# A change to a kernel

A Trainium2 kernel in raw Bass. Each change is traced through the code before it is run; then its result is given, and at the end why.

## The inputs

From the reference program:

~~~python
D_MODEL = 1024
BATCH = 1
SEQ = 256
DEPTH = 2
GRID_W = 64
CTX_LEN = 256
ROPE_THETA = 10000.0
NORM_EPS = 1e-6
NEG_INF = -1e30
BLOCK = 128
WINDOW = 128
A_HEADS = 8
A_KV_HEADS = 2
A_HEAD_DIM = 64
B_HEADS = 4
B_QK_DIM = 64
B_V_DIM = 2 * B_QK_DIM
A_Q_W = A_HEADS * A_HEAD_DIM
A_KV_W = A_KV_HEADS * A_HEAD_DIM
B_QK_W = B_HEADS * 2 * B_QK_DIM
B_V_W = B_HEADS * B_V_DIM
AB_Q_W = A_Q_W + B_QK_W
AB_IN_W = AB_Q_W + 2 * A_KV_W + B_QK_W + B_V_W
AB_OUT_W = A_Q_W + B_V_W
C_HEADS = 16
C_Q_LORA = 384
C_KV_LORA = 256
C_NOPE = 64
C_ROPE = 32
C_V = 64
C_IN_W = C_Q_LORA + C_KV_LORA + C_ROPE
C_OUT_W = C_HEADS * C_V
FFN_HIDDEN = ((8 * D_MODEL + 3 * 256 - 1) // (3 * 256)) * 256
N_EVEN = (DEPTH + 1) // 2
N_ODD = DEPTH // 2
F32 = jnp.float32
DEPTH_2 = 1
HGRN_HEADS = 4
HGRN_DK = 128
HGRN_DV = 128
HGRN_WIDTH = HGRN_HEADS * HGRN_DK
HGRN_CHUNK = 64
SGU_GROUPS = 4
SGU_CHUNK = 128
SGU_WIDTH = 512
SGU_GROUP_DIM = SGU_WIDTH // SGU_GROUPS
N_EXPERTS = 16
EXPERT_FF = 2048
def setup_inputs(seed=0):
    out = dict(first_inputs(seed))
    for name, value in second_inputs(seed + 1).items():
        if name != "x":
            out[name + "_2"] = value
    return out
def setup_inputs(seed=0):
    import zlib
    import numpy as np
    out = dict(_drawn_inputs(seed))
    spreads = {}
    factors = {'ab_sink': 8.0,
     'diff_lambda': 2.82,
     'diff_subln_g': 2.972,
     'mla_q_norm_g': 8.0,
     'mla_kv_norm_g': 3.647,
     'ctx_2': 6.524,
     'c_ctx_2': 8.0,
     'ada_b_2': 2.875,
     'norm_mix_w_2': 3.489,
     'norm_ffn_w_2': 3.742,
     'hgrn_lb_logits_2': 8.0,
     'hgrn_norm_w_2': 8.0,
     'sgu_norm_w_2': 6.056,
     'sgu_b_2': 6.521}
    for name, (base, spread) in spreads.items():
        noise = np.random.default_rng([zlib.crc32(name.encode()), seed]).standard_normal(out[name].shape)
        drawn = base * np.exp(spread * noise) if base else spread * noise
        out[name] = jnp.asarray(drawn.astype(out[name].dtype))
    for name, factor in factors.items():
        out[name] = (out[name] * factor).astype(out[name].dtype)
    return out
~~~

## The kernel

This version passes the check below. Parts that the changes do not touch are left out, as marked.

~~~python
import math
from contextlib import ExitStack
import concourse.bass as bass
import numpy as np
from concourse import mybir
ALU = mybir.AluOpType
ACT = mybir.ActivationFunctionType
F32 = mybir.dt.float32
U8 = mybir.dt.uint8
AX_X = mybir.AxisListType.X
P = 128
D = 1024
KD = D // P
# ... lines 14 to 20 stand in the diff
NEG = -1e30
WINDOW = 128
AH, AKV, DH = 8, 2, 64
BH, BV = 4, 128
FFN = ((8 * D + 3 * 256 - 1) // (3 * 256)) * 256
KF = FFN // P
# ... lines 27 to 32 left out
NE, EF, CAP = 16, 2048, 32
LEVELS = [64, 32, 16, 8, 4, 2, 1]
SLOTS = 6
SLOT = 4096
BANKS = 8
# ... lines 38 to 56 left out
def tables():
# ... lines 58 to 63 left out
    def rope(dim):
# ... lines 65 to 67 left out
        row = (t // GRID_W).astype(np.float32)[:, None] * inv
# ... lines 69 to 72 left out
        for half in (0, 2 * q):
# ... lines 74 to 113 left out
class Signal:
    def __init__(self, sem):
        self.sem, self.planned = sem, 0
    def plan(self, n):
        base = self.planned
        self.planned += n
        return base
def build(nc, A, tab_f, tab_m, vrows, out):
    es = ExitStack()
    with es:
        def sb(name, shape, dt=F32):
            return es.enter_context(nc.sbuf_tensor(name, shape, dt))
        def sem(name):
            return es.enter_context(nc.semaphore(name))
        ring = sb("ring", [P, SLOTS, SLOT])
        X = sb("X", [P, KD, T2])
# ... lines 130 to 134 left out
        MOD = sb("MOD", [P, 3, 48, 2])
        AMP = sb("AMP", [P, 3, 2, KD, 2])
        GATE = sb("GATE", [P, 2, 2, KD, 2])
        RS = sb("RS", [P, T2])
        SC = sb("SC", [P, KD, 2, 32])
# ... lines 140 to 142 left out
        LB = sb("LB", [P, 6, 8])
        SGS = sb("SGS", [P, 16])
        RTR = sb("RTR", [P, 72])
        ps = es.enter_context(nc.psum_tensor("ps", [P, BANKS, 512], F32))
# ... lines 147 to 149 left out
        def vec(name, i=0, n=1):
            return VEC[:, VT[name] + i:VT[name] + i + n]
        ident, ones = ft("ident"), ft("ones")
        def ar(off, *dims):
            n = int(np.prod(dims))
            a = AR[:, off:off + n]
            if len(dims) == 1:
                return a
            names = "abc"[:len(dims)]
            return a.rearrange(f"p ({' '.join(names)}) -> p {' '.join(names)}", **dict(zip(names, dims)))
        small_loaded = sem("small_loaded")
        slot_loaded = [sem(f"slot_loaded{i}") for i in range(SLOTS)]
        weights_used = sem("weights_used")
        bank_full = [sem(f"bank_full{i}") for i in range(BANKS)]
# ... lines 164 to 192 left out
        squares_ready = [Signal(sem(f"squares_ready_{n}")) for n in ("x", "ctx")]
        folded = [Signal(sem(f"folded_{n}")) for n in ("x", "ctx")]
        rstd_ready = [Signal(sem(f"rstd_ready_{n}")) for n in ("x", "ctx")]
        scaled_ready = [Signal(sem(f"scaled_ready_{n}")) for n in ("x", "ctx")]
# ... lines 197 to 202 stand in the diff
        probs_ready = Signal(sem("probs_ready"))
        o_ready = Signal(sem("o_ready"))
        lat_ready = Signal(sem("lat_ready"))
        logf_ready = Signal(sem("logf_ready"))
        jobs, job_at = [], {}
        def job(label, *dmas):
            job_at[label] = len(jobs)
            jobs.append(dmas)
        def rows(w, r0, r1, c0, c1):
            k, n = (r1 - r0) // P, c1 - c0
            return (lambda s: ring[:, s, 0:k * n].rearrange("p (k n) -> p k n", k=k),
                    w[r0:r1, c0:c1].rearrange("(k p) n -> p k n", p=P))
        def runs(w, r0, r1):
# ... lines 216 to 226 stand in the diff
                def dst(half):
# ... lines 228 to 235 stand in the diff
        def ab_out_jobs(name, which):
            for i in which:
                job((name, i), rows(A["ab_w_out"][0], 0, D, i * 512, (i + 1) * 512))
        ada_jobs(0, range(4))
        ab_in_job(0)
        ab_in_job(1)
        ada_jobs(0, range(4, 6))
# ... lines 243 to 253 stand in the diff
        job("mla_q", rows(mw, 0, D, 0, QL))
        job("mla_kv", rows(mw, 0, D, QL, QL + KVL + ROPE))
# ... lines 256 to 262 stand in the diff
        for i in range(11):
            c = [512, 1024, 1536, 0, 2048, 2560, 3072, 3584, 4096, 4608, 5120][i]
            job(("in2", i), rows(A["w_in_2"][0], 0, D, c, c + 512))
        job("branch_a", rows(A["w_branch_a_2"][0], 0, 512, 0, D))
        job("branch_b", rows(A["w_branch_b_2"][0], 0, 512, 0, D))
        for i in range(2):
            job(("out2", i), rows(A["w_out_2"][0], 0, D, i * 512, (i + 1) * 512))
        for e in range(NE):
            for i in range(8):
                w = A[("expert_w_gate_2", "expert_w_up_2")[i // 4]][0, e]
# ... lines 273 to 276 left out
        loaded_at = []
# ... lines 278 to 282 left out
        def take(pe, key, fixed=False):
            b = BANKS - 1 if fixed else sum(n for n in takes[:TURN]) % TURN
            use = takes[b]
            takes[b] += 1
            place[key] = (b, use + 1)
            if use:
                pe.wait_ge(bank_free[b], use)
            return b
        def mm(out_, lhsT, rhs, start, stop, full=None):
            m = nc.tensor.matmul(out_, lhsT=lhsT, rhs=rhs, start=start, stop=stop)
            if full is not None:
                m.then_inc(bank_full[full], 1)
            elif owed[0]:
                m.then_inc(weights_used, 1)
                owed[0] -= 1
            return m
        def weights(pe, label):
            j = job_at[label]
            pe.wait_ge(slot_loaded[j % SLOTS], loaded_at[j])
            return ring[:, j % SLOTS, :]
        def used():
            owed[0] += 1
            assert owed[0] == 1
        def full_of(eng, key):
            b, use = place[key]
            eng.wait_ge(bank_full[b], use)
            return b
        def freed(eng, key):
            b, use = place[key]
            eng.wait_ge(bank_free[b], use)
        def pe_dense(pe, key, w, col, H_, T, K=KD, M=P, pre=None):
            b = take(pe, key)
            for k in range(K):
                if pre is not None:
                    pre.ready(pe, k)
                mm(ps[0:M, b, 0:T], w[:, k, col:col + M], H_[:, k, 0:T], k == 0, k == K - 1,
                   b if k == K - 1 else None)
        class Chain:
            def __init__(self, eng, own):
                self.eng, self.own, self.n = eng, own, 0
            def step(self, ins):
                self.n += 1
                ins.then_inc(self.own, 1)
                self.eng.wait_ge(self.own, self.n)
            def mark(self, ins, sig, value):
                s = sig.sem if isinstance(sig, Signal) else sig
                ins.then_inc(s, 1)
                self.eng.wait_ge(s, value)
            def free(self, ins, key):
                b, use = place[key]
                ins.then_inc(bank_free[b], 1)
                self.eng.wait_ge(bank_free[b], use)
        V = nc.vector
        S = nc.scalar
# ... lines 337 to 342 left out
        def pe_vectors(pe):
            pe.wait_ge(small_loaded, SMALL)
            for i in range(3):
                b = take(pe, ("vec", i))
                nc.tensor.transpose(ps[:, b, 0:P], VROW[:, i, :], ident).then_inc(bank_full[b], 1)
        def dve_vectors(c):
# ... lines 349 to 351 left out
                c.free(V.tensor_copy(VEC[:, i * P:(i + 1) * P], ps[:, b, 0:P]), ("vec", i))
            V.tensor_scalar(LAM[:, 4:5], vec("subln"), 1.0 - LAM_INIT, None, ALU.mult).then_inc(vec_ready, 1)
        def act_cond(c):
            c.eng.wait_ge(vec_ready, 1)
            for i, n in enumerate(("c", "c_ctx", "c_2", "c_ctx_2")):
                ins = S.activation(SC[:, :, i // 2, i % 2], vec(n, 0, 8), ACT.Silu)
                if i < 3:
                    c.step(ins)
            ins.then_inc(cond_ready, 1)
            smooth_table()
        def dve_small(c):
# ... lines 363 to 367 left out
            lo = [LB[:, i, :].rearrange("p (d h) -> p d h", d=2) for i in range(6)]
# ... lines 369 to 376 left out
        def dve_lam(c):
# ... lines 378 to 380 left out
            c.step(V.tensor_tensor(LB[:, 3, :], LB[:, 1, :], LB[:, 2, :], ALU.add))
            c.step(V.reciprocal(LB[:, 4, :], LB[:, 3, :]))
# ... lines 383 to 390 stand in the diff
                take(pe, ("ada", l, g), fixed=True)
            b = place[("ada", l, g)][0]
            w = weights(pe, ("ada", l, n)).rearrange("p (k n) -> p k n", k=2)
            for kk in range(2):
                k = 2 * i + kk
                for j in range(4):
                    mm(ps[32 * j:32 * j + 32, b, :], SC[:, k, l // 2, :], w[:, kk, j * 512:(j + 1) * 512],
                       k == 0, k == 7, b if k == 7 and j == 3 else None)
            used()
        def pe_ada_turn(pe, l, g):
# ... lines 401 to 433 stand in the diff
                pe_ada_job(pe, 0, n)
            pe_ada_turn(pe, 0, 0)
        def dve_adaln0(c):
# ... lines 437 to 452 stand in the diff
                b = take(pe, (name, n))
                for a in range(2):
                    for t in range(2):
                        m = nc.tensor.transpose(ps[:, b, a * TX + t * P:a * TX + (t + 1) * P],
                                                stage[:, t0 + t, (2 * n + a) * P:(2 * n + a + 1) * P], ident)
                m.then_inc(bank_full[b], 1)
        def dve_load(c, name, half):
            for n in range(4):
                b = full_of(c.eng, (name, n))
                c.free(V.tensor_copy(X[:, 2 * n:2 * n + 2, HALF[half]], ps[:, b, :].rearrange("p (a t) -> p a t", a=2)),
# ... lines 463 to 472 left out
        class Pre:
# ... lines 474 to 487 left out
            def act_shift(self, c):
                for k in range(KD):
                    c.eng.wait_ge(scaled_ready[self.half].sem, self.sc + k + 1)
                    c.mark(S.activation(H[:, k, self.t], H[:, k, self.t], ACT.Identity,
                                        bias=MOD[:, self.l, 24 * self.w + k, self.half:self.half + 1]),
# ... lines 493 to 518 left out
        class Post:
            def __init__(self, name, l, w, half, Y, acc):
                self.name, self.l, self.w, self.half, self.t, self.Y = name, l, w, half, HALF[half], Y
                self.ACC, self.SQ = ar(acc, TX), (ar(acc + TX, TX), ar(acc + 2 * TX, TX))
                self.sq = squares_ready[half].plan(KD)
                self.fold = folded[half].plan(KD - 1)
                self.rs = rstd_ready[half].plan(1)
                self.x = x_ready[half].plan(KD)
            def act_chunk(self, c, k):
                b = full_of(c.eng, (self.name, k))
                if k >= 3:
                    c.eng.wait_ge(folded[self.half].sem, self.fold + k - 2)
                c.mark(S.activation(self.SQ[(k - 1) % 2] if k else self.ACC, ps[:, b, 0:TX], ACT.Square),
                       squares_ready[self.half], self.sq + k + 1)
                c.free(S.activation(self.Y(k), ps[:, b, 0:TX], ACT.Copy,
                                    scale=GATE[:, self.l, self.w, k, self.half:self.half + 1]), (self.name, k))
            def act_rs(self, c):
                act_rstd(c, ("sum", self.name), rstd_ready[self.half], self.rs, D, TX, RS[:, self.t])
            def pe(self, pe):
                b = take(pe, ("sum", self.name))
                pe.wait_ge(folded[self.half].sem, self.fold + KD - 1)
                mm(ps[:, b, 0:TX], ones, self.ACC, True, True, b)
            def dve_chunk(self, c, k):
                if k:
                    c.eng.wait_ge(squares_ready[self.half].sem, self.sq + k + 1)
                    c.mark(V.tensor_tensor(self.ACC, self.ACC, self.SQ[(k - 1) % 2], ALU.add), folded[self.half],
                           self.fold + k)
            def dve_add(self, c, k):
                if k == 0:
                    c.eng.wait_ge(rstd_ready[self.half].sem, self.rs + 1)
                freed(c.eng, (self.name, k))
                c.step(V.tensor_tensor(self.Y(k), self.Y(k), RS[:, self.t], ALU.mult))
                c.mark(V.tensor_tensor(X[:, k, self.t], X[:, k, self.t], self.Y(k), ALU.add), x_ready[self.half],
                       self.x + k + 1)
        def act_norms(c, post, pre):
            post.act_rs(c)
            pre.act(c, lambda e, k: e.wait_ge(x_ready[post.half].sem, post.x + k + 1))
# ... lines 556 to 562 left out
        PR = ar(12288, 2, 2, 512)
        PT = ar(14336, 2, 4, P)
# ... lines 565 to 568 left out
        class Attention:
# ... lines 570 to 578 left out
            def pe(self, pe):
                n = len(self.units)
                given = 0
                for i, u in enumerate(self.units):
# ... lines 583 to 590 left out
                    m.then_inc(bank_full[b], 1)
# ... lines 592 to 601 left out
            def dve_stats(self, c, i):
# ... lines 603 to 610 left out
                if u.sink is not None:
                    c.step(V.tensor_scalar(st[:, 0:1], st[:, 0:1], u.scale, u.sink, ALU.mult, ALU.max))
                    ins = V.tensor_scalar(st[:, 2:3], st[:, 0:1], -1.0, None, ALU.mult)
                else:
                    ins = V.tensor_scalar(st[:, 2:2 + n], st[:, 0:n], -u.scale, None, ALU.mult)
# ... lines 616 to 628 left out
            def act(self, c):
# ... lines 630 to 632 left out
                for i, u in enumerate(self.units):
# ... lines 634 to 636 left out
                    dst = PT[:, i % 2, 0:u.nk // P, :].rearrange("p a b -> p (a b)")
# ... lines 638 to 641 left out
            def dve_probs(self, c, i):
# ... lines 643 to 651 left out
                ins = V.tensor_scalar(p0, p0, st[:, 3:4], None, ALU.mult)
                if n == 2:
                    c.step(ins)
                    c.step(V.tensor_tensor(st[:, 4:5], st[:, 4:5], LAM[:, 6:7], ALU.mult))
                    ins = V.scalar_tensor_tensor(out=p0, in0=PR[:, i % 2, 1, 0:u.nk], scalar=st[:, 4:5], in1=p0,
# ... lines 657 to 673 left out
                    self.dve_beside(c, i)
                self.dve_out(c, n - 1)
        HID = ar(0, KF, T2)
# ... lines 677 to 685 stand in the diff
                        if pre is not None and g + j == 0:
                            pre.ready(pe, k)
                        mm(ps[:, b, j * TX:(j + 1) * TX], w[:, k, g * 256 + j * P:g * 256 + (j + 1) * P],
                           H[:, k, HALF[s]], k == 0, k == KD - 1, b if j and k == KD - 1 else None)
            if s == 0:
                used()
        def act_w13(c, l, i, s, n, prior):
            b = full_of(c.eng, ("g", l, i, s))
            if prior is not None:
                freed(c.eng, ("u", l) + prior)
            c.free(S.activation(TG[:, n % 2, :], ps[:, b, :], ACT.Silu), ("g", l, i, s))
        def dve_w13(c, l, i, s, n):
            freed(c.eng, ("g", l, i, s))
            b = full_of(c.eng, ("u", l, i, s))
# ... lines 700 to 710 stand in the diff
        FFN0 = []
        for i in range(NW + KD + LAG):
            if i >= LAG:
                FFN0.append((0, i - LAG))
            if i < NW + KD:
                FFN0.append((1, i))
# ... lines 717 to 726 stand in the diff
                    pre0f[0].pe(pe)
                if (s, i) == (0, NW + KD - LAG):
                    post0f[1].pe(pe)
                if (s, i) == (0, NW + KD - LAG + 1):
                    pre1a[1].pe(pe)
        def act_ffn0(c):
            for s, i in FFN0:
                if i < NW:
# ... lines 735 to 738 left out
                else:
                    post0f[s].act_chunk(c, i - NW)
                if (s, i) == (1, NW + KD - 1):
                    act_norms(c, post0f[1], pre1a[1])
            post0f[0].act_rs(c)
            pre1a[0].act_squares(c, lambda e, k: e.wait_ge(x_ready[0].sem, post0f[0].x + k + 1))
# ... lines 745 to 764 stand in the diff
                    pre2a[1].pe(pe)
        def act_ffn1(c):
            for i in range(NW):
                act_w13(c, 1, i, 0, i, (i - 2, 0) if i >= 2 else None)
            smooth_table()
            for n in range(KD):
                post1f.act_chunk(c, n)
                if n == 1:
                    pre2a[1].act_squares(c, lambda e, k: freed(e, ("ctx2", k // 2)))
                if n == 4:
                    pre2a[1].act_rs(c)
# ... lines 776 to 784 stand in the diff
                    for k in range(1, KD):
                        pre2a[1].dve_fold(c, k)
                if n == 4:
                    pre2a[1].dve_scale(c)
        QK = ar(0, 14, T2)
# ... lines 790 to 847 left out
        def dve_item(c, s, n):
            if ITEMS[n][0] == "qk" and ITEMS[n][3] == 4:
                b = full_of(c.eng, ("qk", s, 4))
                for g in range(2):
                    for h in range(2):
                        ins = V.tensor_copy(QK[64 * h:64 * h + 64, 4 + g, HALF[s]], ps[64 * g:64 * g + 64, b, 0:TX])
# ... lines 854 to 876 left out
        def dve_rope(c, i, dst, key, tmp, cos, sin, rows=P):
# ... lines 878 to 940 left out
        def dve_beside_ctx(c, i):
            if i in AB_BESIDE:
                dve_item(c, 0, AB_BESIDE[i])
            if i in (15, 20):
                dve_ada_rows(c, 0, 1 if i == 15 else 2)
            if i in (17, 22):
                dve_ada_turned(c, 0, 1 if i == 17 else 2)
            if i == 22:
# ... lines 949 to 955 stand in the diff
                    pe.wait_ge(o_ready.sem, sub_o[1] + BH)
                    for qc in (2, 3):
                        freed(pe, ("o", ("a", AH - 1, qc)))
                pe_out_chunk(pe, "yc", "ab_out_ctx", n, lambda k: H[:, k, TX:T2])
            pe_subln_beside(pe, 0, i)
        def act_beside_x(c, i):
            if i % 2 and i < 16:
# ... lines 963 to 969 stand in the diff
        def pe_ab_out(pe):
            pe.wait_ge(o_ready.sem, sub_o[0] + BH)
            for qc in range(2):
                freed(pe, ("o", ("a", AH - 1, qc)))
            for n in range(KD):
                pe_out_chunk(pe, "y0", "ab_out", n, lambda k: H[:, k, 0:TX])
                if n == 0:
                    post0a[1].pe(pe)
# ... lines 978 to 1103 left out
        mla_units = []
# ... lines 1105 to 1113 left out
        BC = [ar(7168, HH, T2), ar(9216, HH, T2)]
        E_, QE, KE = ar(11264, HH, TX), ar(12288, HH, TX), ar(13312, HH, TX)
# ... lines 1116 to 1138 left out
        def act_hgrn_in(c):
# ... lines 1140 to 1154 left out
            for d in range(2):
# ... lines 1156 to 1158 left out
                for h in range(HH):
                    end = BC[d][:, h, T2 - 1:T2] if d == 0 else BC[d][:, h, TX:TX + 1]
                    ins = S.activation(E_[:, h, :], BC[d][:, h, TX:T2], ACT.Exp, scale=-1.0, bias=end)
                    c.mark(ins, left_ready, 4 * d + h + 1)
        def dve_hgrn_in(c):
# ... lines 1164 to 1170 left out
            for d in range(2):
                for h in range(HH):
                    c.eng.wait_ge(logf_ready.sem, 4 * d + h + 1)
                    c.step(V.tensor_scalar(FG[d][:, h, :], FG[d][:, h, :], -1.0, 1.0, ALU.mult, ALU.add))
                    for half in range(2):
# ... lines 1176 to 1178 left out
                        ins = V.tensor_tensor_scan(v, one, v, 0.0, ALU.mult, ALU.add)
                        (c.mark(ins, sums_ready, 4 * d + h + 1) if half else c.step(ins))
            for d in range(2):
# ... lines 1182 to 1185 left out
                for t in range(2):
                    b = full_of(c.eng, ("kwt", d, t))
                    dst = BC[d][:, :, TX + t * P:TX + (t + 1) * P]
# ... lines 1189 to 1191 left out
        def pe_hgrn_state(pe):
            for d in range(2):
                pe.wait_ge(kw_ready, d + 1)
                for t in range(2):
# ... lines 1196 to 1198 left out
                    m.then_inc(bank_full[b], 1)
# ... lines 1200 to 1242 left out
        def act_hgrn_scores(c):
            def raw_copies(n):
                for name, j, _, dst in beside(n):
                    b = full_of(c.eng, (name, j))
                    src = ps[:, b, 0:TX] if name != "sv" else ps[:, b, :].rearrange("p (a t) -> p a t", a=2)
# ... lines 1248 to 1254 left out
            for d in range(2):
                c.eng.wait_ge(qk_ready, len(LEV) + 1 + d)
                ins = S.activation(E_[:], BC[d][:, :, 0:TX], ACT.Exp)
                c.mark(ins, decay_ready, len(LEV) + 1 + d)
        def dve_hgrn_scores(c):
            def exponents(n):
# ... lines 1261 to 1263 left out
                at = s - 1 if d == 0 else s
# ... lines 1265 to 1293 left out
            for g in range(2):
                b = full_of(c.eng, ("o2", g))
                ins = V.tensor_copy(O2[:, 2 * g:2 * g + 2, :], ps[:, b, :].rearrange("p (a t) -> p a t", a=2))
# ... lines 1297 to 1313 left out
        def pe_gates(pe):
# ... lines 1315 to 1330 left out
            m.then_inc(bank_full[b], 1)
# ... lines 1332 to 1370 left out
        def dve_gates(c):
# ... lines 1372 to 1380 left out
            for t in range(2):
# ... lines 1382 to 1385 left out
                ins = V.reduce_sum(SGS[:, 4 * t:4 * t + 4],
# ... lines 1387 to 1421 left out
        YE = ar(9216, 4, D)
        AFT, LEFT, HIT = ar(9216, TX), ar(9472, TX), ar(9728, TX)
        OVER, EVEN, TOP = ar(9984, TX), ar(10240, TX), ar(10496, 4, 8)
        PLACE, CNT = ar(10528, 4, 8), ar(10560, 8)
        DIAG = ar(10752, KD, P)
# ... lines 1427 to 1447 left out
        def pe_route(pe, pre):
# ... lines 1449 to 1452 left out
            def tokens(t, g):
# ... lines 1454 to 1456 left out
                m.then_inc(bank_full[b], 1)
# ... lines 1458 to 1462 left out
            m.then_inc(bank_full[b], 1)
# ... lines 1464 to 1470 left out
            m.then_inc(bank_full[b], 1)
# ... lines 1472 to 1475 left out
            m.then_inc(bank_full[b], 1)
# ... lines 1477 to 1487 left out
        def dve_route(c):
# ... lines 1489 to 1504 left out
            src = aff
            for i in range(4):
                c.step(V.max(TOP[0:NE, i, :], src))
                if i < 3:
# ... lines 1509 to 1512 left out
                    src = left
            at = PLACE[0:NE, :, :]
# ... lines 1515 to 1533 left out
            for lo, hi in ((0, 4), (4, NE)):
                for t in range(2):
                    p3 = PICK[:, t, :].rearrange("p (e s) -> p e s", e=NE)[:, lo:hi, :]
                    ins = V.tensor_tensor(p3, ft("slot").unsqueeze(1).broadcast_to([P, hi - lo, CAP]),
# ... lines 1538 to 1540 left out
            for t in range(2):
                p3 = PICK[:, t, :].rearrange("p (e s) -> p e s", e=NE)
                g3 = PICKG[:, t, :].rearrange("p (e s) -> p e s", e=NE)
                ins = V.tensor_tensor(g3, p3, aff3[:, t, :].unsqueeze(2).broadcast_to([P, NE, CAP]), ALU.mult)
                (c.mark(ins, pick_ready, 3) if t else c.step(ins))
            for half in range(2):
                ins = V.tensor_tensor(DIAG[:, 4 * half:4 * half + 4, :], ident.unsqueeze(1).broadcast_to([P, 4, P]),
                                      MOD[:, 2, 40 + 4 * half:44 + 4 * half, 0:1].broadcast_to([P, 4, P]), ALU.mult)
                c.mark(ins, amp_ready, half + 1)
        def pe_first_expert(pe):
# ... lines 1551 to 1553 left out
            for h in range(2):
# ... lines 1555 to 1560 left out
                m.then_inc(bank_full[b], 1)
            for t in range(2):
                for g in range(2):
# ... lines 1564 to 1566 left out
                    m.then_inc(bank_full[b], 1)
# ... lines 1568 to 1599 left out
        def pe_experts(pe):
            for e in range(NE):
# ... lines 1602 to 1622 left out
                m.then_inc(bank_full[b], 1)
# ... lines 1624 to 1647 left out
        def dve_experts(c):
            for e in range(NE):
# ... lines 1650 to 1663 left out
                for t in range(4):
                    ins = V.tensor_tensor(YE[32 * q:32 * q + 32, g, t * TX:(t + 1) * TX], ps[32 * t:32 * t + 32, b, 0:TX],
# ... lines 1666 to 1679 left out
        def dve_final(c):
            for t in range(2):
                for h in range(2):
                    b = full_of(c.eng, ("comb", 3, t, h))
                    xt = XT[:, t, h * 512:(h + 1) * 512]
                    c.free(V.tensor_tensor(xt, xt, ps[:, b, :], ALU.add), ("comb", 3, t, h))
# ... lines 1686 to 1688 left out
            for t in range(2):
                c.eng.wait_ge(rstd_ready[0].sem, fin_rs + t + 1)
                c.mark(V.scalar_tensor_tensor(out=OUT[:, t, :].rearrange("p (a n) -> p a n", a=4),
                                              in0=XT[:, t, :].rearrange("p (a n) -> p a n", a=4),
# ... lines 1693 to 1699 stand in the diff
        for s in (1, 0):
# ... lines 1701 to 1714 stand in the diff
        pre2a = [Pre(("pre2a", s), 2, 0, s, (10240, 12288)[s]) for s in range(2)]
        h_sq, h_rs, og_o = squares_ready[0].plan(2), rstd_ready[0].plan(2), o_ready.plan(4)
        pre2f = Pre("pre2f", 2, 1, 0, 13312)
# ... lines 1718 to 1725 left out
        def _(pe):
# ... lines 1727 to 1735 left out
            freed(pe, ("qk", 1, 4))
            attn_ctx.pe(pe)
            pe.wait_ge(roped.sem, rope_base + len(ROPED))
# ... lines 1739 to 1745 stand in the diff
            pe.wait_ge(roped.sem, qrope + 8)
            for h in range(CH):
                freed(pe, ("km", h))
# ... lines 1749 to 1751 left out
            attn1.pe(pe)
# ... lines 1753 to 1768 left out
        def _(sp):
            sp.dma_start(VROW, vrows).then_inc(small_loaded, 16)
            sp.dma_start(FTAB[:, 0:FT_FIRST], tab_f[:, 0:FT_FIRST]).then_inc(small_loaded, 16)
            sp.dma_start(XIN[:, 2:4, :], A["ctx"][0].rearrange("(t p) n -> p t n", p=P)).then_inc(ctx0_loaded, 16)
            sp.dma_start(XIN[:, 0:2, :], A["x"][0].rearrange("(t p) n -> p t n", p=P)).then_inc(x_loaded, 16)
            for j, dmas in enumerate(jobs):
# ... lines 1775 to 1777 left out
                if j >= SLOTS:
                    sp.wait_ge(weights_used, j - SLOTS + 1)
                for dst, src in dmas:
                    sp.dma_start(dst(s), src).then_inc(slot_loaded[s], 16)
# ... lines 1782 to 1786 left out
        def _(pool):
            pool.dma_start(LV.rearrange("p a b -> p (a b)"), A["diff_lambda"].rearrange("l a b -> l (a b)")
                           .broadcast_to([P, 256])).then_inc(side_loaded, 16)
            pool.dma_start(SINK[:], A["ab_sink"][0:1, :].broadcast_to([P, AH])).then_inc(side_loaded, 16)
            pool.dma_start(MASKF, tab_m).then_inc(side_loaded, 16)
            pool.wait_ge(x_ready[0].sem, post1a.x + KD)
            pool.dma_start(CTX2, A["ctx_2"][0].rearrange("(t p) n -> p t n", p=P)).then_inc(ctx_loaded, 16)
            for g in range(2):
                freed(pool, ("o2", g))
            pool.dma_start(WS, A["sgu_w_2"][0].rearrange("g t s -> t g s")).then_inc(late_loaded, 16)
            pool.dma_start(SGN, A["sgu_norm_w_2"][0:1, :].broadcast_to([P, 512])).then_inc(late_loaded, 16)
            pool.dma_start(RW, A["router_w_2"][0].rearrange("(k p) e -> p k e", p=P)).then_inc(late_loaded, 16)
            pool.dma_start(SGB[0:1, :], A["sgu_b_2"].rearrange("l g t -> l (g t)")).then_inc(late_loaded, 16)
# ... lines 1800 to 1838 left out
        def _(dve):
# ... lines 1840 to 1851 left out
            dve_lam(c)
            dve_ab_in(c)
# ... lines 1854 to 1868 stand in the diff
            dve_ffn1(c)
            dve_norms(c, post1f, pre2a[0])
# ... lines 1871 to 1901 left out
~~~

## The check

Each version is built for the chip and then run in the instruction-level simulator with its race detector on. The run must end, and the outputs must be finite and agree with the reference within bounds. A version can fail by a data race, a semaphore race, a deadlock, NaN or inf, wrong values, a read of memory that it has not written, or a refusal by the build. The simulator fills memory that was never written with NaN and refuses most reads of bytes that still belong to an earlier tile.

## Change 1, to the kernel above

~~~diff
--- before.py
+++ after.py
@@ -14,7 +14,7 @@
 TX = 256
 T2 = 2 * TX
 HALF = (slice(0, TX), slice(TX, T2))
-LAG = 3
+LAG = 2
 GRID_W = 64
 THETA = 10000.0
 EPS = 1e-6
@@ -197,6 +197,7 @@
         h_ready = [Signal(sem(f"h_ready_{n}")) for n in ("x", "ctx")]
         x_ready = [Signal(sem(f"x_ready_{n}")) for n in ("x", "ctx")]
         sub_squares = Signal(sem("sub_squares"))
+        row_done = Signal(sem("row_done"))
         sub_rstd = Signal(sem("sub_rstd"))
         roped = Signal(sem("roped"))
         stat_ready = Signal(sem("stat_ready"))
@@ -216,11 +217,14 @@
             k, n = (r1 - r0) // P, w.shape[-1]
             return (lambda s: ring[:, s, 0:k * n].rearrange("p (k n) -> p k n", k=k),
                     w[r0:r1, :].rearrange("(p k) n -> p k n", p=P))
-        def ada_jobs(l, which=range(12)):
-            w = A["ada_w_2"][0] if l == 2 else A["ada_w"][l]
+        def ada_jobs(l, which):
+            w = A["ada_w"][l]
             for i in which:
                 g, k = i // 4, 2 * (i % 4)
                 job(("ada", l, i), rows(w, k * P, (k + 2) * P, g * 2048, (g + 1) * 2048))
+        def row_job(l, n):
+            w = A["ada_w"][1] if l == 1 else A["ada_w_2"][0]
+            job(("row", l, n), rows(w, n % 2 * 512, (n % 2 + 1) * 512, n // 2 * 1024, (n // 2 + 1) * 1024))
         def ffn_jobs(l):
             w13, w2 = A["ffn_w13"][l], A["ffn_w2"][l]
             for i in range(KF // 2):
@@ -228,8 +232,11 @@
                     return lambda s: ring[:, s, :].rearrange("p (k g n) -> p k g n", k=KD, g=2)[:, :, half, :]
                 job(("w13", l, i), *((dst(h), w13[:, h * FFN + i * 256:h * FFN + (i + 1) * 256]
                                       .rearrange("(k p) n -> p k n", p=P)) for h in range(2)))
+                row_job(l + 1, i)
             for n in range(KD):
                 job(("w2", l, n), rows(w2, 0, FFN, n * P, (n + 1) * P))
+                if n == 0:
+                    row_job(l + 1, 11)
         AB_COLS = [(0, 512), (512, 1024), (1024, 1280), (1280, 1792), (1792, 2304)]
         def ab_in_job(i):
             job(("ab_in", i), rows(A["ab_w_in"][0], 0, D, *AB_COLS[i]))
@@ -243,11 +250,7 @@
         for i in range(2, 5):
             ab_in_job(i)
         ada_jobs(0, range(6, 12))
-        ada_jobs(1, range(4))
-        ab_out_jobs("ab_out_ctx", (0,))
-        ada_jobs(1, range(4, 8))
-        ab_out_jobs("ab_out_ctx", (1,))
-        ada_jobs(1, range(8, 12))
+        ab_out_jobs("ab_out_ctx", range(2))
         ab_out_jobs("ab_out", range(2))
         ffn_jobs(0)
         mw = A["mla_w_in"][0]
@@ -256,7 +259,6 @@
         for i in range(2):
             job(("wq_b", i), rows(A["mla_wq_b"][0], 0, QL, i * 768, (i + 1) * 768))
         job("wkv_b", rows(A["mla_wkv_b"][0], 0, KVL, 0, 2048))
-        ada_jobs(2)
         for i in range(2):
             job(("mla_out", i), rows(A["mla_w_out"][0], 0, D, i * 512, (i + 1) * 512))
         ffn_jobs(1)
@@ -383,8 +385,6 @@
             c.step(V.tensor_tensor(LB[:, 0, :], LB[:, 1, :], LB[:, 4, :], ALU.mult))
             c.step(V.tensor_scalar(LB[:, 5, :], LB[:, 0, :], -1.0, 1.0, ALU.mult, ALU.add))
         ADA = ar(9728, 2, 512)
-        def ada_row(l, g, i):
-            return X[:, i // 2, TX + (i % 2) * P:TX + (i % 2 + 1) * P] if l == 2 else ADA[:, g % 2, i * P:(i + 1) * P]
         def pe_ada_job(pe, l, n):
             g, i = n // 4, n % 4
             if i == 0:
@@ -401,33 +401,30 @@
             b = take(pe, ("adaT", l, g))
             freed(pe, ("ada", l, g))
             for i in range(4):
-                m = nc.tensor.transpose(ps[:, b, i * P:(i + 1) * P], ada_row(l, g, i), ident)
+                m = nc.tensor.transpose(ps[:, b, i * P:(i + 1) * P], ADA[:, g % 2, i * P:(i + 1) * P], ident)
             m.then_inc(bank_full[b], 1)
         def dve_ada_rows(c, l, g):
             b = full_of(c.eng, ("ada", l, g))
-            if l == 2:
-                ins = V.tensor_copy(X[:, 0:2, TX:T2], ps[:, b, :].rearrange("p (a t) -> p a t", a=2))
-            else:
-                ins = V.tensor_copy(ADA[:, g % 2, :], ps[:, b, :])
-            c.free(ins, ("ada", l, g))
+            c.free(V.tensor_copy(ADA[:, g % 2, :], ps[:, b, :]), ("ada", l, g))
         def dve_ada_turned(c, l, g):
             b = full_of(c.eng, ("adaT", l, g))
             src = ps[:, b, :].rearrange("p (i j s) -> p j i s", i=4, j=4)[:, :, :, 0:2]
             dst = MOD[:, l, 16 * g:16 * g + 16, :].rearrange("p (j i) s -> p j i s", j=4)
             c.free(V.tensor_copy(dst, src), ("adaT", l, g))
-        def dve_mods(c, l, lo=0, hi=6):
+        def dve_mods(c, l, lo, hi, conds=2):
             n = 8 * (hi - lo)
-            bias = vec(f"ada_b{l}", 8 * lo, n).unsqueeze(2).broadcast_to([P, n, 2])
-            c.step(V.tensor_tensor(MOD[:, l, 8 * lo:8 * hi, :], MOD[:, l, 8 * lo:8 * hi, :], bias, ALU.add))
+            cs = slice(0, conds)
+            bias = vec(f"ada_b{l}", 8 * lo, n).unsqueeze(2).broadcast_to([P, n, conds])
+            c.step(V.tensor_tensor(MOD[:, l, 8 * lo:8 * hi, cs], MOD[:, l, 8 * lo:8 * hi, cs], bias, ALU.add))
             for w in range(2):
                 if lo <= 3 * w + 1 < hi:
                     g = vec("norm_g", (l * 4 + 2 * w) * 8, 8) if l < 2 else vec(("norm_mix", "norm_ffn")[w], 0, 8)
-                    c.step(V.scalar_tensor_tensor(out=AMP[:, l, w, :, :], in0=MOD[:, l, 24 * w + 8:24 * w + 16, :],
-                                                  scalar=1.0, in1=g.unsqueeze(2).broadcast_to([P, 8, 2]),
+                    c.step(V.scalar_tensor_tensor(out=AMP[:, l, w, :, cs], in0=MOD[:, l, 24 * w + 8:24 * w + 16, cs],
+                                                  scalar=1.0, in1=g.unsqueeze(2).broadcast_to([P, 8, conds]),
                                                   op0=ALU.add, op1=ALU.mult))
                 if l < 2 and lo <= 3 * w + 2 < hi:
-                    g = vec("norm_g", (l * 4 + 2 * w + 1) * 8, 8).unsqueeze(2).broadcast_to([P, 8, 2])
-                    c.step(V.tensor_tensor(GATE[:, l, w, :, :], MOD[:, l, 24 * w + 16:24 * w + 24, :], g, ALU.mult))
+                    g = vec("norm_g", (l * 4 + 2 * w + 1) * 8, 8).unsqueeze(2).broadcast_to([P, 8, conds])
+                    c.step(V.tensor_tensor(GATE[:, l, w, :, cs], MOD[:, l, 24 * w + 16:24 * w + 24, cs], g, ALU.mult))
         def pe_adaln0(pe):
             pe.wait_ge(cond_ready, 1)
             for n in range(4):
@@ -437,16 +434,64 @@
             dve_ada_rows(c, 0, 0)
             dve_ada_turned(c, 0, 0)
             dve_mods(c, 0, 0, 2)
-        def pe_ada_beside(pe, l, i):
-            if i in (8, 16, 24):
-                pe_ada_turn(pe, l, i // 8 - 1)
-            if i % 2 == 0 and i < 24:
-                pe_ada_job(pe, l, i // 2)
-        def dve_ada_beside(c, l, i):
-            if i in (7, 15, 23):
-                dve_ada_rows(c, l, i // 8)
-            if i in (9, 17, 25):
-                dve_ada_turned(c, l, i // 8 - 1)
+        def row_acc(l, n):
+            both = n < 4
+            at = 13056 if l == 2 else 13312 if both else 13824
+            return ar(at, 2 if both else 1, 1024)
+        def dve_row_job(c, l, n):
+            if n % 2 == 0 and n:
+                dve_row_copy(c, l, n // 2 - 1)
+            if n % 2 == 1 and n > 1:
+                dve_row_turned(c, l, n // 2 - 1)
+            j = job_at[("row", l, n)]
+            c.eng.wait_ge(slot_loaded[j % SLOTS], loaded_at[j])
+            w = ring[:, j % SLOTS, :].rearrange("p (k n) -> p k n", k=4)
+            acc = row_acc(l, n)
+            conds = 2 if n < 4 else 1
+            for kk in range(4):
+                for cond in range(conds):
+                    by = SC[:, 4 * (n % 2) + kk, l // 2, cond:cond + 1]
+                    if n % 2 + kk == 0:
+                        ins = V.tensor_scalar(acc[:, cond, :], w[:, kk, :], by, None, ALU.mult)
+                    else:
+                        ins = V.scalar_tensor_tensor(out=acc[:, cond, :], in0=w[:, kk, :], scalar=by, in1=acc[:, cond, :],
+                                                     op0=ALU.mult, op1=ALU.add)
+                    if kk == 3 and cond == conds - 1:
+                        c.mark(ins, row_done, 12 * (l - 1) + n + 1)
+                    else:
+                        c.step(ins)
+        def pe_row_job(pe, l, n):
+            if n < 12:
+                pe.wait_ge(row_done.sem, 12 * (l - 1) + n + 1)
+                used()
+            if n % 2 == 1:
+                b = take(pe, ("rows", l, n // 2))
+                acc = row_acc(l, n)
+                conds = 2 if n < 4 else 1
+                for half in range(2):
+                    for cond in range(conds):
+                        j = 32 * (2 * half + cond)
+                        mm(ps[j:j + 32, b, :], ones[:, 0:32], acc[:, cond, half * 512:(half + 1) * 512], True, True,
+                           b if half and cond == conds - 1 else None)
+            elif n:
+                b = take(pe, ("rowsT", l, n // 2 - 1))
+                freed(pe, ("rows", l, n // 2 - 1))
+                for i in range(4):
+                    m = nc.tensor.transpose(ps[:, b, i * P:(i + 1) * P], RS[:, i * P:(i + 1) * P], ident)
+                m.then_inc(bank_full[b], 1)
+        def dve_row_copy(c, l, g):
+            b = full_of(c.eng, ("rows", l, g))
+            if g < 2:
+                c.free(V.tensor_copy(RS[:], ps[:, b, :]), ("rows", l, g))
+            else:
+                c.step(V.tensor_copy(RS[0:32, :], ps[0:32, b, :]))
+                c.free(V.tensor_copy(RS[64:96, :], ps[64:96, b, :]), ("rows", l, g))
+        def dve_row_turned(c, l, g):
+            b = full_of(c.eng, ("rowsT", l, g))
+            conds = 2 if g < 2 else 1
+            src = ps[:, b, :].rearrange("p (i h c s) -> p h i c s", i=4, h=2, c=2)[:, :, :, 0:conds, 0]
+            dst = MOD[:, l, 8 * g:8 * g + 8, 0:conds].rearrange("p (h i) c -> p h i c", h=2)
+            c.free(V.tensor_copy(dst, src), ("rowsT", l, g))
         def pe_load(pe, name, stage, t0, loaded):
             pe.wait_ge(loaded, 16)
             for n in range(4):
@@ -677,9 +722,11 @@
         TG = ar(11264, 2, 512)
         def hid(l):
             return HID if l == 0 else ar(0, KF, TX)
-        def pe_w13(pe, l, i, s, pre=None):
+        def pe_w13(pe, l, i, s, pre=None, row=None):
             w = weights(pe, ("w13", l, i)).rearrange("p (k n) -> p k n", k=KD)
             for g, name in enumerate("gu"):
+                if g and row is not None:
+                    pe_row_job(pe, l + 1, row)
                 b = take(pe, (name, l, i, s))
                 for j in range(2):
                     for k in range(KD):
@@ -700,11 +747,15 @@
             dst = hid(l)[:, 2 * i:2 * i + 2, HALF[s]]
             c.free(V.tensor_tensor(dst, TG[:, n % 2, :].rearrange("p (a t) -> p a t", a=2),
                                    ps[:, b, :].rearrange("p (a t) -> p a t", a=2), ALU.mult), ("u", l, i, s))
-        def pe_w2(pe, l, n, s, name):
+        def pe_w2(pe, l, n, s, name, row=None):
             w = weights(pe, ("w2", l, n))[:, 0:KF * P].rearrange("p (k n) -> p k n", k=KF)
             if n == 0:
                 freed(pe, ("u", l, KF // 2 - 1, s))
-            pe_dense(pe, (name, n), w, 0, hid(l)[:, :, HALF[s]], TX, K=KF)
+            b = take(pe, (name, n))
+            for k in range(KF):
+                mm(ps[:, b, 0:TX], w[:, k, :], hid(l)[:, k, HALF[s]], k == 0, k == KF - 1, b if k == KF - 1 else None)
+                if k == KF // 2 and row is not None and row <= 12:
+                    pe_row_job(pe, l + 1, row)
             if s == 0:
                 used()
         NW = KF // 2
@@ -717,10 +768,11 @@
         GATED = [(i, s) for s, i in FFN0 if i < NW]
         def pe_ffn0(pe):
             for s, i in FFN0:
+                row = i - LAG if s == 1 and i >= LAG else None
                 if i < NW:
-                    pe_w13(pe, 0, i, s, pre0f[s] if i == 0 else None)
+                    pe_w13(pe, 0, i, s, pre0f[s] if i == 0 else None, row)
                 else:
-                    pe_w2(pe, 0, i - NW, s, post0f[s].name)
+                    pe_w2(pe, 0, i - NW, s, post0f[s].name, row)
                 if (s, i) == (1, 0):
                     post0a[0].pe(pe)
                 if (s, i) == (1, 1):
@@ -745,20 +797,30 @@
             act_mla_kv(c, 1)
             pre1a[0].act_rs(c)
             pre1a[0].act_shift(c)
+        def dve_rows_beside(c, l, n):
+            if 0 <= n < 12:
+                dve_row_job(c, l, n)
+            if n == 12:
+                dve_row_copy(c, l, 5)
+            if n == 13:
+                dve_row_turned(c, l, 5)
+                dve_mods(c, l, 0, 2)
+                dve_mods(c, l, 2, 6, 1)
         def dve_ffn0(c):
             for s, i in FFN0:
                 if i < NW:
                     dve_w13(c, 0, i, s, GATED.index((i, s)))
                 else:
                     post0f[s].dve_chunk(c, i - NW)
+                dve_rows_beside(c, 1, i - 1 if s == 1 else -1)
                 if (s, i) == (1, NW + KD - 1):
                     dve_norms(c, post0f[1], pre1a[1])
             dve_norms(c, post0f[0], pre1a[0])
         def pe_ffn1(pe):
             for i in range(NW):
-                pe_w13(pe, 1, i, 0, pre1f if i == 0 else None)
+                pe_w13(pe, 1, i, 0, pre1f if i == 0 else None, i - 1 if i else None)
             for n in range(KD):
-                pe_w2(pe, 1, n, 0, post1f.name)
+                pe_w2(pe, 1, n, 0, post1f.name, NW + n - 1)
                 if n == 0:
                     pe_load(pe, "ctx2", CTX2, 0, ctx_loaded)
                 if n == 3:
@@ -776,9 +838,13 @@
                     pre2a[1].act_shift(c)
         def dve_ffn1(c):
             for i in range(NW):
+                dve_rows_beside(c, 2, i)
                 dve_w13(c, 1, i, 0, i)
+            dve_rows_beside(c, 2, NW)
             for n in range(KD):
                 post1f.dve_chunk(c, n)
+                if n in (1, 2):
+                    dve_rows_beside(c, 2, NW + n)
                 if n == 0:
                     dve_load(c, "ctx2", 1)
                 if n == 1:
@@ -949,7 +1015,6 @@
                 dve_mods(c, 0, 2, 6)
             dve_subln_beside(c, 1, i)
         def pe_beside_x(pe, i):
-            pe_ada_beside(pe, 1, i)
             if i % 2 and i < 16:
                 n = i // 2
                 if n == 0:
@@ -963,7 +1028,6 @@
                 post0a[1].act_chunk(c, i // 2)
             act_subln_beside(c, 0, i)
         def dve_beside_x(c, i):
-            dve_ada_beside(c, 1, i)
             if i % 2 and i < 16:
                 post0a[1].dve_chunk(c, i // 2)
             dve_subln_beside(c, 0, i)
@@ -1693,7 +1757,6 @@
                                               scalar=RST[:, 4 + t:5 + t], in1=FWR, op0=ALU.mult, op1=ALU.mult),
                        fin_ready, t + 1)
         QUERIES = (0, 1, 2, 3, 6, 7, 8, 9)
-        y0x = ar(13312, KD, TX)
         y1, yg = ar(8192, KD, TX), ar(5632, KD, TX)
         pre0a = [Pre(("pre0a", s), 0, 0, s, (12288, 11264)[s]) for s in range(2)]
         sub_sq, sub_rs, sub_o = {}, {}, {}
@@ -1701,14 +1764,13 @@
             sub_sq[s], sub_rs[s], sub_o[s] = sub_squares.plan(4), sub_rstd.plan(4), o_ready.plan(4)
         attn_ctx = Attention(ab_units(1), pe_beside_ctx, act_beside_ctx, dve_beside_ctx)
         attn_x = Attention(ab_units(0), pe_beside_x, act_beside_x, dve_beside_x)
-        post0a = [Post("y0", 0, 0, 0, lambda k: y0x[:, k, :], 12288),
+        post0a = [Post("y0", 0, 0, 0, lambda k: QK[:, QUERIES[k], 0:TX], 12288),
                   Post("yc", 0, 0, 1, lambda k: QK[:, QUERIES[k], TX:T2], 11264)]
         pre0f = [Pre(("pre0f", s), 0, 1, s, (12288, 11264)[s]) for s in range(2)]
         post0f = [Post(("ffn0", s), 0, 1, s, lambda k, s=s: H[:, k, HALF[s]], (12288, 13056)[s]) for s in range(2)]
         pre1a = [Pre(("pre1a", s), 1, 0, s, (12288, 13056)[s]) for s in range(2)]
         lat_rs, krope, qrope = rstd_ready[0].plan(2), roped.plan(1), roped.plan(8)
-        attn1 = Attention(mla_units, lambda pe, i: pe_ada_beside(pe, 2, i), lambda c, i: None,
-                          lambda c, i: dve_ada_beside(c, 2, i))
+        attn1 = Attention(mla_units, lambda pe, i: None, lambda c, i: None, lambda c, i: None)
         post1a = Post("y1", 1, 0, 0, lambda k: y1[:, k, :], 10240)
         pre1f = Pre("pre1f", 1, 1, 0, 10240)
         post1f = Post("ffn1", 1, 1, 0, lambda k: yg[:, k, :], 10240)
@@ -1739,7 +1801,6 @@
             for t in range(2):
                 freed(pe, ("vb", 0, t))
             attn_x.pe(pe)
-            pe_ada_beside(pe, 1, 24)
             pe_ab_out(pe)
             pe_ffn0(pe)
             pe_mla_in(pe)
@@ -1854,15 +1915,12 @@
             attn_ctx.dve(c)
             attn_x.dve(c)
             dve_norms(c, post0a[1], pre0f[1])
-            dve_ada_beside(c, 1, 25)
-            dve_mods(c, 1)
             for k in range(KD):
                 post0a[0].dve_chunk(c, k)
             dve_norms(c, post0a[0], pre0f[0])
             dve_ffn0(c)
             dve_mla_in(c)
             attn1.dve(c)
-            dve_mods(c, 2)
             for k in range(KD):
                 post1a.dve_chunk(c, k)
             dve_norms(c, post1a, pre1f)
~~~

### Trace

1. Diff walk.
- LAG goes 3 to 2. Semaphore `row_done` is added.
- `row_job`: 12 jobs per layer, 512 rows by 1024 columns, interleaved in `ffn_jobs`. The ada jobs of layers 1 and 2 go.
- `dve_mods` gets `conds`.
- `row_acc` (AR), `dve_row_job`, `pe_row_job`, `dve_row_copy` (RS) and `dve_row_turned` (MOD) are new, with banks keyed "rows" and "rowsT".
- `pe_w13` and `pe_w2` take `row`. The ffn0/ffn1 loops call the row code.
- Beside hooks and `dve_mods(c, 1)`/`(c, 2)` go. y0 moves from AR 13312 to QK query rows, half 0.

2. Arithmetic of a row. Job n holds k = 4*(n%2)..+3 and columns 1024*(n//2)..+1024, which is 4*1024 = 4096 elements and fills one slot exactly. DVE uses `SC[:, 4 * (n % 2) + kk, l // 2, cond:cond + 1]`, matching `act_cond`'s layout. Only n even with kk 0 initialises; the other seven k terms add. The ones matmul then sums partitions. Six pairs cover 6144 = 48*128 columns.

3. Transposition. Quadrant 32*(2*half+cond) holds one row repeated. After the transpose, bank column i*128 + h*64 + c*32 + s carries model column h*512 + i*128 + p, so the MOD chunk is 8g + 4h + i. `"p (h i) c"` agrees. For g >= 2 only quadrants 0 and 64 are written and only those are copied, and only c = 0 is taken. RS partitions 32–63 and 96–127 hold g = 1's finite values, so the full transpose reads no unwritten bytes.

4. PSUM flags. Each matmul starts and stops alone in its own quadrant. The Trainium skill's page on PSUM says `first_mm` clears one bank over the written quadrants, so the four do not disturb each other. The `pe_w2` group broken at k = 11 sits in another bank, as `take` rotates.

5. Does DVE see SC? It never waits on `cond_ready` itself. PE waits on it in `pe_adaln0`, and DVE waits on bank_full of ("ada",0,0) afterwards, so the order is transitive.

6. Ring order in ffn0. FFN0 runs (1,0),(1,1),(0,0),(1,2),(0,1),(1,3)... Relative jobs: w13_i = 2i, row_i = 2i+1. Releases: (0,0) job 0; (1,2) row 0, job 1; (0,1) job 2; (1,3) job 3. Order matches the job list. At the start of (1,i) 2(i-2) increments are made, allowing jobs up to 2i+1; w13_i is 2i. Tight, and it fits with LAG 2.
 Tail: w2_0 = 22, row 11 = 23, w2_1 = 24, w2_2 = 25. (1,11) has 18 released, limit 23. (1,12) has 20, limit 25, needs 24. (1,13) has 22, limit 27, needs 25. No starvation.

7. `used()` asserts owed == 1. Before each row job the g group, or k = 0..11 of w2, has emitted non-full matmuls, which clear an older debt. After it, either the ones matmul (half 0, cond 0, not full) or the next u or w2 matmul takes it. That increment follows PE's wait on `row_done`, so SP cannot reload a slot DVE still reads.

8. Row handshake in ffn0. DVE does row n after its (1,n+1); PE does row n in (1,n+2).
 - n = 0: DVE at (1,1), PE at (1,2).
 - n = 2: DVE at (1,3) first copies rows 0, which PE filled in row job 1 at (1,3) before u.
 - n = 3: DVE at (1,4) needs rowsT 0, from PE row job 2 at (1,4).
 - Last: PE row 11 at (1,13), DVE copy at (1,13), PE row 12 at (1,14), DVE turned at (1,14).
 `row <= 12` stops later calls. `row_done` values 1..12 for l = 1 and 13..24 for l = 2 are consecutive.

9. Accumulator reuse. Could n = 4 overwrite what PE reads for rows 1? `dve_row_job` calls `dve_row_copy(c, l, 1)` first, whose bank_full wait follows PE's last read. n = 2 is guarded likewise by rows 0.

10. AR overlap, l = 1: 13312..15360 for n < 4, then 13824..14848. Attention's PR ends at 14336 and PT at 15360; both are finished, since DVE's `full_of` on u(1,0) follows attention on PE. `post0f[1]` uses 13056..13824, beginning at (1,11), adjacent and disjoint. y0 no longer sits there. l = 2: 13056..15104, then 13056..14080; yg ends at 7680, post1f at 11008, TG at 12288. `pre2a[1]` begins at 12288; its extent is left out, though bases 12288 and 13056 are paired for pre1a. CTX2's address is also left out.

11. RS. Do norms still need it? In ffn0 `dve_norms(c, post0a[0], pre0f[0])` precedes all rows on DVE. ACT's next write, `post0f[1].act_rs`, waits for a sum PE issues after (0,17), past the last transpose at (1,14). In ffn1 the last transpose is in w2 n = 2 and pre2a[1]'s sum comes after n = 3. Ordered.

12. y0 in QK half 0. ACT writes after bank_full of y0's chunk, which comes after attn_x's last PE read. HID covers the same bytes, but DVE's first `dve_w13` follows `dve_norms` of post0a[0], whose steps wait for completion. yc occupies the other half.

13. LAG hooks. (0,17) emits post0f[1]'s sum and (0,18), the last item, emits pre1a[1]'s. ACT stalls in `act_norms` at (1,18) meanwhile; PE needs only four further takes, fewer than one turn. At the start: g, u, sum, g, u, sum, then (0,0); the reused bank of g(1,0) is freed by ACT once both sums are out. No cycle.

14. ffn1. DVE does row i before w13 i; PE does row i-1 within w13 i. DVE row 2 waits for rows 0, made by PE row 1 in iteration 2, needing only row_done 14, already made. Row 11 waits for rowsT 4 from w2 n = 0. Copy 5 falls after chunk 1, turned 5 after chunk 2. The take order w2_0, rowsT, four ctx2, w2_1, rows 5 only reuses w2_0's bank, which ACT frees.

15. Modulations. l = 1 mods come at (1,14), before pre1a[1] at (1,18); l = 2 at n = 2, before `dve_scale` at n = 4. Chunks 0..15 have both conditions, as g < 2. From 16 on only condition 0 is made. The later printed users, post1a, pre1f, post1f, pre2f and DIAG, all take half 0.

16. Weighing. No printed fault. The riskiest access is DVE's use of ring slots under PE's release, closed by `pe.wait_ge(row_done.sem, ...)` ahead of `used()`. The residual doubt is the unseen placement of CTX2 and of Pre's scratch against 13056..15104. The forecast is a pass.

Verdict before the run: it passes the check (chance of passing: 83 in 100).

### Result

The version passed the check. It also gave the right result on a Trainium2 chip.

## Why change 1 passed

A near version read memory that it had not written, or went out of bounds:

~~~text
RuntimeError: Attempt to read data for sbuf tensor MOD (id: 13) accessed memory that's partially uninitialized
~~~

From that version to this one:

~~~diff
--- before.py
+++ after.py
@@ -412,17 +412,18 @@
             dst = MOD[:, l, 16 * g:16 * g + 16, :].rearrange("p (j i) s -> p j i s", j=4)
             c.free(V.tensor_copy(dst, src), ("adaT", l, g))
-        def dve_mods(c, l, lo=0, hi=6):
+        def dve_mods(c, l, lo, hi, conds=2):
             n = 8 * (hi - lo)
-            bias = vec(f"ada_b{l}", 8 * lo, n).unsqueeze(2).broadcast_to([P, n, 2])
-            c.step(V.tensor_tensor(MOD[:, l, 8 * lo:8 * hi, :], MOD[:, l, 8 * lo:8 * hi, :], bias, ALU.add))
+            cs = slice(0, conds)
+            bias = vec(f"ada_b{l}", 8 * lo, n).unsqueeze(2).broadcast_to([P, n, conds])
+            c.step(V.tensor_tensor(MOD[:, l, 8 * lo:8 * hi, cs], MOD[:, l, 8 * lo:8 * hi, cs], bias, ALU.add))
             for w in range(2):
                 if lo <= 3 * w + 1 < hi:
                     g = vec("norm_g", (l * 4 + 2 * w) * 8, 8) if l < 2 else vec(("norm_mix", "norm_ffn")[w], 0, 8)
-                    c.step(V.scalar_tensor_tensor(out=AMP[:, l, w, :, :], in0=MOD[:, l, 24 * w + 8:24 * w + 16, :],
-                                                  scalar=1.0, in1=g.unsqueeze(2).broadcast_to([P, 8, 2]),
+                    c.step(V.scalar_tensor_tensor(out=AMP[:, l, w, :, cs], in0=MOD[:, l, 24 * w + 8:24 * w + 16, cs],
+                                                  scalar=1.0, in1=g.unsqueeze(2).broadcast_to([P, 8, conds]),
                                                   op0=ALU.add, op1=ALU.mult))
                 if l < 2 and lo <= 3 * w + 2 < hi:
-                    g = vec("norm_g", (l * 4 + 2 * w + 1) * 8, 8).unsqueeze(2).broadcast_to([P, 8, 2])
-                    c.step(V.tensor_tensor(GATE[:, l, w, :, :], MOD[:, l, 24 * w + 16:24 * w + 24, :], g, ALU.mult))
+                    g = vec("norm_g", (l * 4 + 2 * w + 1) * 8, 8).unsqueeze(2).broadcast_to([P, 8, conds])
+                    c.step(V.tensor_tensor(GATE[:, l, w, :, cs], MOD[:, l, 24 * w + 16:24 * w + 24, cs], g, ALU.mult))
         def pe_adaln0(pe):
             pe.wait_ge(cond_ready, 1)
@@ -804,5 +805,6 @@
             if n == 13:
                 dve_row_turned(c, l, 5)
-                dve_mods(c, l)
+                dve_mods(c, l, 0, 2)
+                dve_mods(c, l, 2, 6, 1)
         def dve_ffn0(c):
             for s, i in FFN0:
~~~

The new row jobs build condition 1 only for the first two column groups. `dve_row_turned` uses `conds = 2 if g < 2 else 1`, so `MOD[:, l, 0:16, :]` is filled for both conditions, while chunks 16 to 47 receive condition 0 alone.

The first reader is `dve_mods` at n == 13. The calls `dve_mods(c, l, 0, 2)` and `dve_mods(c, l, 2, 6, 1)`, with `cs = slice(0, conds)` on the MOD, AMP and GATE operands, read exactly what was written. The first call covers chunks 0 to 15 for both conditions; the second covers chunks 16 to 47 for condition 0. The norm amplitude of w = 0 needs chunks 8 to 15 and falls in the first call.

The near version called `dve_mods(c, l)` with `lo=0, hi=6`, and its bias add read `MOD[:, l, 8 * lo:8 * hi, :]`, including condition 1 of chunks 16 to 47, which nothing had written. The message names MOD as "partially uninitialized", which fits that add. The message names no instruction, but in the order of DVE's code that add is the first read of the unwritten chunks. The rule, that unwritten bytes may as a rule not be read, comes from the check and the message.

The printed later users of those chunks take half 0. The near version on a chip is not run.

The trace in hindsight. The forecast was right. Step 15 came nearest: it says "From 16 on only condition 0 is made" and checks the later users. It does not test the reads inside `dve_mods` itself, where the near version failed; step 1 only lists `conds`.

The recounted ring limits, `row_done` values, AR ranges and bank layout hold. Step 6 counts the ring for ffn0 only; the same count for ffn1 is missing. Steps 13 and 14 rest on the length of a bank turn, `TURN`, whose value is not printed.

Step 10 left open the extent of Pre's scratch and the address of CTX2. The passing run shows no clash there in the simulator, and the chip run gave the right result.

To carry over. When a change makes a producer write only part of a shared table, such as one condition of MOD from a given chunk on, compare the slices of every reader with what is written. Begin with the in-place add that follows the producer, even if no later step uses its extra results.
